# Transformer with attention, gated convolutions, cross-attention and product-key experts

A Trainium2 kernel in Tile, and a series of changes to it. Each change is traced through the code, then its result is given.

The residual stream lives feature-major in `xT`, eight slices of 128 features by 256 tokens, and `residual` and `residual2` add a block's projection to it in place. `Weights.pieces` loads 2048-column weight chunks into `raw` and splits each 1024-column piece into `whi` and `wlo`; `mm3` forms a product from three matmuls on the two halves, while pieces named in `whole` are multiplied unsplit against `h32`. TensorE writes banks of the tags `mm`, `lg`, `pt` and `po`, and ScalarE and VectorE evacuate them. Between the two halves of the model `xT` is turned into its normalized form in place with `final_g` and the row made from `r1`. Tile derives all semaphores and slot waits from the order of accesses, and generators such as `conv_cf` and `topk` trace extra VectorE work through `step`.

## The inputs

The reference program's inputs, by name, type and shape:

~~~text
x: float32 [1, 256, 1024]
c: float32 [1, 1024]
ada_w: float32 [2, 1024, 9216]
ada_b: float32 [2, 9216]
norm_g: float32 [2, 3, 1024]
ffn_w_in: float32 [2, 2, 1024, 5632]
ffn_w_out: float32 [2, 2, 2816, 1024]
a_w_qkv: float32 [1, 1024, 3072]
a_w_o: float32 [1, 1024, 1024]
a_lambda: float32 [1, 4, 64]
a_subln_g: float32 [1, 128]
rel_bias: float32 [32, 8]
kv_ada_w: float32 [1024, 2048]
kv_ada_b: float32 [2048]
kv_norm_g: float32 [1024]
kv_w: float32 [1024, 2048]
fgate_w: float32 [1024, 16]
fgate_b: float32 [16]
b_w_q: float32 [1, 1024, 1024]
b_w_o: float32 [1, 1024, 1024]
final_g: float32 [1024]
mem_2: float32 [1, 256, 1024]
norm_mix_g_2: float32 [1, 1024]
w_in_2: float32 [1, 1024, 7168]
cf_b_pw1_2: float32 [1, 2048]
sc_conv_w_2: float32 [1, 3, 1024]
sc_w_out_2: float32 [1, 1024, 1024]
cf_conv_w_2: float32 [1, 31, 1024]
cf_conv_b_2: float32 [1, 1024]
cf_ln_g_2: float32 [1, 1024]
cf_ln_b_2: float32 [1, 1024]
cf_w_pw2_2: float32 [1, 1024, 1024]
cf_b_pw2_2: float32 [1, 1024]
w_mix_out_2: float32 [1, 1024, 1024]
norm_xa_g_2: float32 [1, 1024]
norm_mem_g_2: float32 [1, 1024]
w_q_2: float32 [1, 1024, 1024]
w_kv_2: float32 [1, 1024, 2048]
w_xo_2: float32 [1, 1024, 1024]
norm_peer_g_2: float32 [1, 1024]
w_peer_q_2: float32 [1, 1024, 2048]
peer_subkeys_2: float32 [1, 2, 128, 128]
peer_u_2: float32 [1, 16384, 1024]
peer_v_2: float32 [1, 16384, 1024]
final_norm_g_2: float32 [1024]
~~~

## The kernel

This version passes the check below. Parts that the changes do not touch are left out, as marked.

~~~python
import math
from contextlib import ExitStack, nullcontext
import numpy as np
import concourse.bass as bass
import concourse.tile as tile
from concourse import mybir
from concourse._compat import with_exitstack
F32 = mybir.dt.float32
F32R = mybir.dt.float32r
BF16 = mybir.dt.bfloat16
U32 = mybir.dt.uint32
AF = mybir.ActivationFunctionType
ALU = mybir.AluOpType
PSUM = bass.MemoryType.PSUM
D = 1024
T = 256
KT = 8
FH = 2816
FKT = FH // 128
TE = T + 2
EPS = 1e-6
BIG = 1e30
NEG = -3.0e38
NB = 32
LAM0 = 0.8 - 0.6 * math.exp(-0.3 * 0)
VEC = {}
# ... lines 27 to 35 left out
NVEC = _n
def t5_bucket(rel):
    n = np.maximum(rel, 0)
    me = NB // 2
    nf = np.maximum(n, 1).astype(np.float32)
    large = me + (np.log(nf / me) / math.log(128 / me) * (NB - me)).astype(np.int32)
    return np.where(n < me, n, np.minimum(large, NB - 1))
@with_exitstack
def forward(ctx: ExitStack, tc: tile.TileContext, io, out, tap=None):
    nc = tc.nc
    pe, act, dve, pool, sync = nc.tensor, nc.scalar, nc.vector, nc.gpsimd, nc.sync
    const = ctx.enter_context(tc.tile_pool(name="const", bufs=1))
    xp = ctx.enter_context(tc.tile_pool(name="xp", bufs=1))
    hp = ctx.enter_context(tc.tile_pool(name="hp", bufs=1))
    ps = ctx.enter_context(tc.tile_pool(name="ps", bufs=4, space=PSUM))
    wkp = [None]
    BANKS = {"mm": 3, "lg": 2, "pt": 1, "po": 2}
    def bank(tag, shape):
        return ps.tile(shape, F32, tag=tag, name=tag, bufs=BANKS[tag])
    def mm_bank(shape):
        return bank("mm", shape)
    def work(tag, shape, dt=F32, bufs=2, pool_=None):
        return (pool_ or wkp[0]).tile(shape, dt, tag=tag, name=tag, bufs=bufs)
    cst = const.tile([128, 4, 128], F32, name="cst")
    vec = const.tile([128, NVEC], F32, name="vec")
    xT = xp.tile([128, KT, T], F32, name="xT")
    ones0 = const.tile([128, 256], F32, name="ones0")
    ones = ones0[:, 0:128]
    eps_c = const.tile([128, 1], F32, name="eps_c")
# ... lines 65 to 68 left out
    def v(name, i=0, n=1):
        c = VEC[name][0] + i
        return vec[:, c:c + n]
    class Weights:
        def __init__(self, pool_, raw_bufs, bufs):
            self.p, self.rb, self.b = pool_, raw_bufs, bufs
            self.raw = None
        def pieces(self, src, n=2048, whole=(), loads=1):
            raw = self.p.tile([128, 2048], F32, tag="raw", name="raw", bufs=self.rb)
            for i in range(loads):
                c = slice(i * n // loads, (i + 1) * n // loads)
                last_load[0] = sync.dma_start(out=raw[:, c], in_=src[:, c])
            o = 0
            while o < n:
                m = min(1024, n - o)
                yield (raw[:, o:o + m],) if o // 1024 in whole else self.split(raw[:, o:o + m], m)
                o += m
        def split(self, r, m):
            hi = self.p.tile([128, 1024], F32R, tag="whi", name="whi", bufs=self.b)
            lo = self.p.tile([128, 1024], F32R, tag="wlo", name="wlo", bufs=self.b)
            act.activation(hi[:, :m], r, AF.Copy)
            dve.tensor_tensor(lo[:, :m], r, hi[:, :m], op=ALU.subtract)
            return hi, lo
    background = []
    gate = [None]
    last_load = [None]
    rate = [1.0, 0.0]
    def step(n=1):
        for _ in range(n):
            while background:
                try:
                    next(background[0])
                    break
                except StopIteration:
                    background.pop(0)
    def tick():
        rate[1] += rate[0]
        while rate[1] >= 1.0:
            rate[1] -= 1.0
            step()
    def mm3(o, a, b, start, stop):
        pe.matmul(o, a[0], b[0], start=start, stop=False)
        pe.matmul(o, a[0], b[1], start=False, stop=False)
        pe.matmul(o, a[1], b[0], start=False, stop=stop)
    def tok(h, k, a=0, b=T):
        return h[0][:, k, a:b], h[1][:, k, a:b]
    def blk(piece, k, n=128):
        return piece[0][:, k * n:(k + 1) * n], piece[1][:, k * n:(k + 1) * n]
    def split_into(pair_hi, pair_lo, src, func=AF.Copy, **kw):
        act.activation(pair_hi, src, func, **kw)
        dve.tensor_tensor(pair_lo, src, pair_hi, op=ALU.subtract)
    class Stat:
        def __init__(self, on_pe=False):
            self.ps = bank("po", [128, 2, 128])
            self.acc = None
            self.k = 0
            self.on_pe = on_pe
        def sum(self, sq, first, last_):
            for t in range(2):
                o, b = (self.ps, ones0) if first and t == 0 else (self.ps[:, t, :], ones)
                pe.matmul(o, sq[:, t * 128:(t + 1) * 128], b, start=first and t == 0,
                          stop=last_ and t == 1, skip_group_check=True)
        def add(self, ap, scale=1.0):
            sq = work("sq", [128, T], bufs=3)
            act.activation(sq, ap, AF.Square, scale=scale)
            self.k += 1
            if self.on_pe:
                self.sum(sq, self.k == 1, self.k == KT)
            elif self.k == KT:
                self.sum(self.acc, True, False)
                self.sum(sq, False, True)
            elif self.acc is None:
                self.acc = sq
            else:
                acc = work("sqa", [128, T], bufs=3)
                pool.tensor_tensor(acc, self.acc, sq, op=ALU.add)
                self.acc = acc
        def rstd(self):
            r = work("rstd", [128, 2], bufs=3)
            act.activation(r, self.ps[:, :, 0], AF.Sqrt, scale=1.0 / D, bias=eps_c)
            dve.reciprocal(r, r)
            return r
        def rstd_after(self, r1):
            r = work("rstd", [128, 2], bufs=3)
            dve.tensor_tensor(r, r1, r1, op=ALU.mult)
            dve.tensor_tensor(r, self.ps[:, :, 0], r, op=ALU.mult)
            act.activation(r, r, AF.Sqrt, scale=1.0 / D, bias=eps_c)
            dve.reciprocal(r, r)
            return r
    def along_row(r):
        o = bank("pt", [128, T])
        for t in range(2):
            pe.matmul(o[:, t * 128:(t + 1) * 128], r[:, t:t + 1].to_broadcast([128, 128]), ident,
                      start=True, stop=True)
        return o
    def h_tiles():
        return (hp.tile([128, KT, TE], F32R, tag="hhi", name="hi"), hp.tile([128, KT, TE], F32R, tag="hlo", name="lo"))
    class Norm:
        def __init__(self, a, b=None, h=None):
            self.a, self.b = a, b
            self.h = h_tiles() if h is None else h
            if b is not None and h is None:
                hi, lo = (t[:, :, T:TE] for t in self.h)
                bb = b.unsqueeze(2).to_broadcast([128, KT, 2])
                act.activation(hi, bb, AF.Copy)
                dve.tensor_tensor(lo, bb, hi, op=ALU.subtract)
        def add(self, k):
            hi, lo = tok(self.h, k)
            act.activation(hi, xT[:, k, :], AF.Copy, scale=self.a[:, k:k + 1])
            dve.scalar_tensor_tensor(lo, xT[:, k, :], self.a[:, k:k + 1], hi, op0=ALU.mult, op1=ALU.subtract)
        def scaled_by(self, st, r=None):
            self.row = along_row(st.rstd() if r is None else r)
            self.row_s = const.tile([128, T], F32, tag="row", name="row", bufs=1)
            act.activation(self.row_s, self.row, AF.Copy)
            return self
# ... lines 184 to 200 left out
        def scale(self, keep=None, r=None):
            row = self.row if r is None else along_row(r)
            for k in range(KT):
                hi, lo = tok(self.h, k)
                t = work("nt", [128, T], bufs=3) if keep is None else keep[:, k, :]
                dve.scalar_tensor_tensor(t, xT[:, k, :], self.a[:, k:k + 1], row, op0=ALU.mult, op1=ALU.mult)
                if self.b is None:
                    split_into(hi, lo, t)
                else:
                    act.activation(hi, t, AF.Identity, bias=self.b[:, k:k + 1])
                    gate[0] = dve.scalar_tensor_tensor(lo, t, self.b[:, k:k + 1], hi, op0=ALU.add, op1=ALU.subtract)
    def fm_pair(p0, p1, h):
        o = [mm_bank([128, T]), mm_bank([128, T])]
        for k in range(KT):
            for oo, pp in zip(o, (p0, p1)):
                mm3(oo, blk(pp, k), tok(h, k), k == 0, k == KT - 1)
        return o
    def fm_one(p, h, h32=None):
        o = mm_bank([128, T])
        for k in range(KT):
            if len(p) == 1:
                pe.matmul(o, p[0][:, k * 128:(k + 1) * 128], h32[:, k, :], start=(k == 0), stop=(k == KT - 1))
                continue
            mm3(o, blk(p, k), tok(h, k), k == 0, k == KT - 1)
        return o
    def proj_fm(W, name, h, consume, c0=0, c1=None, whole=(), h32=None, ahead=None, norm=None, wide=False):
        src = io[name]
        for c in range(c0, src.shape[0] if c1 is None else c1):
            late = (norm is not None) + (norm is not None or wide) if c == c0 else norm is not None and c == c0 + 1
            it = iter(ahead) if ahead and c == c0 else W.pieces(src[c], whole=() if late else whole)
            if norm is not None and c == c0:
                o = norm.pair(next(it), next(it), keep=h32)
            elif late:
                o = fm_pair(next(it), next(it), h)
            else:
                o = (fm_one(p, h, h32) for p in it)
            for i, oo in enumerate(o):
                consume(2 * c + i, oo)
            tick()
    def proj_tm(W, src, h, dst, scale=None):
        o = [mm_bank([128, T]), mm_bank([128, T])]
        it = W.pieces(src)
        for half in range(2):
            p = next(it)
            for kk in range(4):
                k = half * 4 + kk
                for t in range(2):
                    mm3(o[t], tok(h, k, t * 128, t * 128 + 128),
                        blk(p, kk, 256), k == 0, k == KT - 1)
        for t in range(2):
            act.activation(dst[:, t, :], o[t], AF.Copy, scale=1.0 if scale is None else scale[:, t:t + 1])
        tick()
    wsk = ExitStack()
    wp = wsk.enter_context(tc.tile_pool(name="wp", bufs=1))
    wkp[0] = wsk.enter_context(tc.tile_pool(name="wk", bufs=1))
    W = Weights(wp, 3, 4)
    xkv = wsk.enter_context(tc.tile_pool(name="xkv", bufs=1))
    xa_k = xkv.tile([128, KT, T], F32, name="xa_k")
    xa_v = xkv.tile([128, 2, D], F32, name="xa_v")
    first = ExitStack()
    adap = first.enter_context(tc.tile_pool(name="adap", bufs=1))
    msk = ExitStack()
    memp = msk.enter_context(tc.tile_pool(name="memp", bufs=1))
    act.preload_act_table(AF.Sqrt)
    memT = memp.tile([128, KT, T], F32, name="memT")
    for k in (0, 4):
        sync.dma_start(out=memT[:, k:k + 4, :], in_=io["memT"][:, k:k + 4, :])
        if k == 0:
            sync.dma_start(out=vec, in_=io["vec"])
    mods = {}
    def after(ref):
        return tc.issue_after(ref[0].ins) if ref[0] is not None else nullcontext()
    def ada_part(src, chunk0, bias, name):
        acc = const.tile([128, KT], F32, name=f"acc_{name}")
        for c in range(4):
            raw = adap.tile([128, 2, D], F32, tag="araw", name="araw", bufs=2)
            with after(last_load):
                sync.dma_start(out=raw, in_=src[chunk0 + c])
            for i in range(2):
                with after(gate):
                    dve.tensor_tensor_reduce(
                        out=raw[:, i, :], in0=raw[:, i, :], in1=cb, scale=1.0, scalar=0.0,
                        op0=ALU.mult, op1=ALU.add, accum_out=acc[:, 2 * c + i:2 * c + i + 1])
            if c < 3:
                yield
        m = const.tile([128, KT], F32, name=f"mod_{name}")
        dve.tensor_tensor(m, acc, bias, op=ALU.add)
        kind = name[-3:-1]
        if kind == "sc":
            g = v("kv_norm_g", 0, 8) if name[0] == "k" else v(
                "norm_g", (int(name[0]) * 3 + int(name[-1]) - 1) * 8, 8)
            dve.scalar_tensor_tensor(m, m, 1.0, g, op0=ALU.add, op1=ALU.mult)
        elif kind == "gt" and name[-1] != "2":
            dve.tensor_scalar(m, m, 0.5, None, op0=ALU.mult)
        mods[name] = m
        yield
    def ada_all():
        parts = [f"{k}{n}" for n in (1, 2, 3) for k in ("sh", "sc", "gt")]
        for layer in range(2):
            if layer == 1:
                for i, nm in enumerate(("k_sh1", "k_sc1")):
                    yield from ada_part(io["kv_ada"], 4 * i, v("kv_ada_b", 8 * i, 8), nm)
            for i, nm in enumerate(parts):
                yield from ada_part(io[f"ada{layer}"], 4 * i, v("ada_b", 72 * layer + 8 * i, 8),
                                    f"{layer}_{nm}")
    ada = ada_all()
    background.append(ada)
    def mod(name):
        while name not in mods:
            next(ada)
        return mods[name]
    gm_ = v("norm_mem_g_2", 0, 8)
    hm = [memp.tile([128, KT, T], F32R, name=n) for n in ("mhi", "mlo")]
    st = Stat(on_pe=True)
    for k in range(KT):
        st.add(memT[:, k, :])
        hi, lo = tok(hm, k)
        act.activation(hi, memT[:, k, :], AF.Copy, scale=gm_[:, k:k + 1])
        dve.scalar_tensor_tensor(lo, memT[:, k, :], gm_[:, k:k + 1], hi, op0=ALU.mult, op1=ALU.subtract)
    ahead = list(W.pieces(io["w_xk"][0], loads=2))
    sync.dma_start(out=cst, in_=io["cst"])
    cb = adap.tile([128, D], F32, name="cb")
    sync.dma_start(out=cb, in_=bass.AP(tensor=io["c"].tensor, offset=io["c"].offset, ap=[[0, 128], [1, D]]))
    rm = st.rstd()
    act.activation(cb, cb, AF.Silu)
    rm_row = memp.tile([128, T], F32, name="rm_row")
    act.activation(rm_row, along_row(rm), AF.Copy)
    def xa_k_evac(n, o):
        dve.tensor_tensor(xa_k[:, n, :], o, rm_row, op=ALU.mult)
    proj_fm(W, "w_xk", hm, xa_k_evac, wide=True, ahead=ahead)
    sync.dma_start(out=xT, in_=io["xT"])
    for c in range(4):
        proj_tm(W, io["w_xv"][c], hm, xa_v[:, :, c * 256:(c + 1) * 256], scale=rm)
    msk.close()
    rate[0] = 0.6
    st = Stat(on_pe=True)
    for k in range(KT):
        st.add(xT[:, k, :])
    def residual(n, o, s, st, norm):
        dve.scalar_tensor_tensor(xT[:, n, :], o, s, xT[:, n, :], op0=ALU.mult, op1=ALU.add)
        st.add(xT[:, n, :])
        norm.add(n)
    def ffn(f, norm, gate, following, more=None, done=False):
        with tc.tile_pool(name="ff", bufs=1) as fp:
            ghi = fp.tile([128, FKT, T], F32R, name="ghi")
            glo = fp.tile([128, FKT, T], F32R, name="glo")
            src = io[f"ffn_in{f}"]
            h = norm.h
            for j in range(FKT):
                it = W.pieces(src[j])
                if j == 0 and not done:
                    og, ou = norm.pair(next(it), next(it))
                elif j < 2:
                    og, ou = fm_pair(next(it), next(it), h)
                else:
                    og = fm_one(next(it), h)
                    ou = fm_one(next(it), h)
                sg = work("sil", [128, T], bufs=2)
                act.activation(sg, og, AF.Silu)
                pr = work("pr", [128, T], bufs=2)
                dve.tensor_tensor(pr, sg, ou, op=ALU.mult)
                split_into(ghi[:, j, :], glo[:, j, :], pr)
                tick()
            tc.keep_in_program_order(act.preload_act_table(AF.Sqrt))
            s = mod(gate)
            st = Stat()
            nxt = following()
            src = io[f"ffn_out{f}"]
            def stream():
                for c in range(src.shape[0]):
                    for p in W.pieces(src[c]):
                        for k in range(8):
                            yield blk(p, k)
                    tick()
            wb = stream()
            for n in range(KT):
                o = mm_bank([128, T])
                for k in range(FKT):
                    mm3(o, next(wb), (ghi[:, k, :], glo[:, k, :]), k == 0, k == FKT - 1)
                residual(n, o, s[:, n:n + 1], st, nxt)
                if more is not None:
                    more.add(xT[:, n, :], scale=v("final_g", n))
        return st, nxt
    def norm_of(sc, sh):
        return Norm(mod(sc), mod(sh))
    norm = norm_of("0_sc1", "0_sh1")
    norm.scale(r=st.rstd())
    st, norm = ffn(0, norm, "0_gt1", lambda: norm_of("0_sc2", "0_sh2"), done=True)
    if tap:
        tap("x_ffn0", xT)
    rate[0] = 0.4
    with tc.tile_pool(name="aa", bufs=1) as ap_:
        h = norm.scaled_by(st).h
        V = ap_.tile([128, 2, D], F32, name="V")
        TB = ap_.tile([128, 8, 256], F32, name="TB")
        olo = ap_.tile([128, 8, 256], F32R, name="olo")
        qk = {}
        qz = [ap_.tile([128, 2, 256], F32, name=f"qz{i}") for i in range(4)]
        for t in qz:
            pool.memset(t[64:128, 0, :], 0.0)
            pool.memset(t[0:64, 1, :], 0.0)
        def a_q(n, o):
            t = qz[n % 4]
            for m in range(2):
                rows = slice(m * 64, m * 64 + 64)
                act.activation(t[rows, m, :], o[rows, :], AF.Copy, scale=-0.125)
            qk["q", n] = t
        def a_k(n, o):
            t = ap_.tile([128, 256], F32, tag="kT", name="kT", bufs=4)
            act.activation(t, o, AF.Copy)
            qk["k", n] = t
        def a_head(hd, ss):
            qT, kT = qk.pop(("q", hd)), qk.pop(("k", hd))
            e = ap_.tile([128, 2, 384], F32, tag="e", name="e", bufs=2)
            nmx = ap_.tile([128, 4], F32, tag="nmx", name="nmx", bufs=2)
            s = ap_.tile([128, 4], F32, tag="sm", name="sm", bufs=2)
# ... lines 417 to 427 left out
            rs = ap_.tile([128, 4], F32, tag="rs", name="rs", bufs=2)
            dve.reciprocal(rs, s)
            dve.tensor_scalar(rs[:, 2:4], rs[:, 2:4], nlam, None, op0=ALU.mult)
            w = ap_.tile([128, 384], F32, tag="w", name="w", bufs=2)
# ... lines 432 to 438 left out
            wT = ap_.tile([128, 384], F32, tag="wT", name="wT", bufs=2)
# ... lines 440 to 445 left out
            o = ap_.tile([128, 2, 128], F32, tag="on", name="on", bufs=4)
# ... lines 447 to 460 left out
        def a_v(c):
            proj_tm(W, io["a_v"][c], h, V[:, :, c * 256:(c + 1) * 256])
        late = []
        for g in range(4):
            proj_fm(W, "a_q", h, a_q, g, g + 1, norm=norm if g == 0 else None)
            proj_fm(W, "a_k", h, a_k, g, g + 1, wide=(g == 0))
            if g == 0:
                oh = ap_.tile([32, 384], F32, tag="w", name="oh", bufs=2)
                rb = ap_.tile([32, 8], F32, name="rb")
                sync.dma_start(out=oh, in_=io["t5"])
                sync.dma_start(out=rb, in_=io["rel_bias"])
                mrow = ap_.tile([8, 384], F32, tag="wT", name="mrow", bufs=2)
# ... lines 473 to 476 left out
                gneg = ap_.tile([8, 384], F32, tag="w", name="gneg", bufs=2)
                dve.scalar_tensor_tensor(gneg, pf, -1.0, mrow, op0=ALU.mult, op1=ALU.add)
                TF = ap_.tile([128, 8, 256], F32, tag="ohi", name="TF")
# ... lines 480 to 485 left out
                lamb = ap_.tile([128, 4, 64], F32, name="lamb")
                la = io["a_lambda"]
                sync.dma_start(out=lamb, in_=bass.AP(tensor=la.tensor, offset=la.offset, ap=[[0, 128], [64, 4], [1, 64]]))
                lj = ap_.tile([128, 64], F32, name="lj")
                ls = ap_.tile([128, 2], F32, name="ls")
# ... lines 491 to 493 left out
                le = ap_.tile([128, 2], F32, name="le")
                act.activation(le, ls, AF.Exp)
                nlam = ap_.tile([128, 1], F32, name="nlam")
                dve.tensor_tensor(nlam, le[:, 1:2], le[:, 0:1], op=ALU.subtract)
                dve.tensor_scalar(nlam, nlam, -LAM0, None, op0=ALU.add)
                g08 = ap_.tile([128, 1], F32, name="g08")
# ... lines 500 to 504 left out
                ohi = ap_.tile([128, 8, 256], F32R, tag="ohi", name="ohi")
            if g < 3:
                a_v(g + 1)
            ss = ap_.tile([128, 4], F32, tag="ss", name="ss", bufs=2)
# ... lines 509 to 513 left out
            rr = ap_.tile([128, 4], F32, tag="rr", name="rr", bufs=2)
# ... lines 515 to 532 left out
    bp = bsk.enter_context(tc.tile_pool(name="bp", bufs=1))
    kA = bp.tile([128, 16, T], F32, name="kA")
    vB = bp.tile([128, 2, D], F32, name="vB")
    FN = bp.tile([16, T], F32, name="FN")
# ... lines 537 to 539 left out
    with tc.tile_pool(name="kvp", bufs=1) as kp:
        hk = norm.scaled_by(st, r).h
        fg = kp.tile([128, KT, 16], F32, name="fg")
        fgh = kp.tile([128, KT, 16], F32R, name="fgh")
        fgl = kp.tile([128, KT, 16], F32R, name="fgl")
        fb = kp.tile([16, 1], F32, name="fb")
# ... lines 546 to 548 left out
        def k_evac(n, o):
            for i in range(2):
                act.activation(kA[0:64, 2 * n + i, :], o[64 * i:64 * i + 64, :], AF.Copy)
# ... lines 552 to 555 left out
        zb = kp.tile([16, T], F32, name="zb")
        dve.tensor_scalar(zb, z, fb, None, op0=ALU.add)
        az = kp.tile([16, T], F32, name="az")
# ... lines 559 to 562 left out
        lft = kp.tile([128, 2, 16], F32, name="lft")
# ... lines 564 to 571 left out
        FT = kp.tile([16, T], F32, name="FT")
# ... lines 573 to 585 left out
    with tc.tile_pool(name="ba", bufs=1) as ap_:
        h = norm.scaled_by(st).h
        ohi = ap_.tile([128, KT, 256], F32R, name="bohi")
        olo = ap_.tile([128, KT, 256], F32R, name="bolo")
        mask = ap_.tile([128, 256], F32, name="mask")
# ... lines 591 to 593 left out
        qA = ap_.tile([128, 16, T], F32, name="qA")
# ... lines 595 to 597 left out
        def b_q(n, o):
            for i in range(2):
                act.activation(qA[0:64, 2 * n + i, :], o[64 * i:64 * i + 64, :], AF.Copy, scale=-0.125)
        def b_pair(n):
            po = bank("po", [128, 2, 2, 128])
            o = ap_.tile([128, 2, 128], F32, tag="on", name="on", bufs=2)
            cols = slice(n * 128, n * 128 + 128)
            for i in range(2):
# ... lines 606 to 609 left out
                e = ap_.tile([128, 384], F32, tag="e", name="e", bufs=3)
                nmx = ap_.tile([128, 2], F32, tag="nmx", name="nmx", bufs=3)
                s_ = ap_.tile([128, 2], F32, tag="sm", name="sm", bufs=3)
# ... lines 613 to 622 left out
                wT = ap_.tile([128, 384], F32, tag="wT", name="wT", bufs=2)
# ... lines 624 to 647 left out
    gfm = const.tile([128, KT], F32, name="gfm")
# ... lines 649 to 655 left out
    background.clear()
    r1 = st.rstd()
    r12 = st2.rstd_after(r1)
    dve.tensor_tensor(r12, r12, r1, op=ALU.mult)
    def residual2(n, o, st, norm):
        dve.tensor_tensor(xT[:, n, :], o, xT[:, n, :], op=ALU.add)
        st.add(xT[:, n, :])
        norm.add(n)
    with tc.tile_pool(name="cv", bufs=1) as cp:
        h32 = cp.tile([128, KT, T], F32, name="h32")
        h = norm.scaled_by(st, r12).h
        cf = cp.tile([128, KT, 288], F32, name="cf")
        cfc = cp.tile([128, KT, T], F32, name="cfc")
        scx = cp.tile([128, KT, 258], F32, name="scx")
        gsc = cp.tile([128, KT, T], F32, name="gsc")
        gcf = cp.tile([128, KT, T], F32, name="gcf")
        pool.memset(cf[:, :, 0:30], 0.0)
        pool.memset(scx[:, :, 0:2], 0.0)
        ready = [0]
        def conv_cf():
            for i in range(KT):
                while i >= ready[0]:
                    yield
                dve.tensor_scalar(cfc[:, i, :], cf[:, i, 0:T], v("cf_conv_w_2", i * 31), v("cf_conv_b_2", i),
                                  op0=ALU.mult, op1=ALU.add)
                for j in range(1, 31):
                    dve.scalar_tensor_tensor(cfc[:, i, :], cf[:, i, j:j + T], v("cf_conv_w_2", i * 31 + j),
                                             cfc[:, i, :], op0=ALU.mult, op1=ALU.add)
                    yield
        held = {}
        def cf_evac(n, o):
            i = n // 2
            if n % 2 == 0:
                held["a"] = o
                return
            sg = work("sil", [128, T], bufs=2)
            act.activation(sg, o, AF.Sigmoid, bias=v("cf_b_pw1_2", 8 + i))
            dve.scalar_tensor_tensor(cf[:, i, 30:30 + T], held["a"], v("cf_b_pw1_2", i), sg,
                                     op0=ALU.add, op1=ALU.mult)
            ready[0] = i + 1
            step(4)
        def scx_evac(n, o):
            i = n // 2
            if n % 2 == 0:
                t = work("pr", [128, T], bufs=2)
                act.activation(t, o, AF.Copy)
                held["c"] = t
                return
            dve.tensor_tensor(scx[:, i, 2:2 + T], held["c"], o, op=ALU.mult)
            step(6)
        yhi = cp.tile([128, KT, T], F32R, tag="phi", name="yhi", bufs=2)
        ylo = cp.tile([128, KT, T], F32R, tag="plo", name="ylo", bufs=2)
        def scb_evac(i, o):
            t = cp.tile([128, T], F32, tag="sct", name="sct", bufs=2)
            dve.tensor_scalar(t, scx[:, i, 0:T], v("sc_conv_w_2", i * 3), None, op0=ALU.mult)
            for j in (1, 2):
                dve.scalar_tensor_tensor(t, scx[:, i, j:j + T], v("sc_conv_w_2", i * 3 + j), t,
                                         op0=ALU.mult, op1=ALU.add)
            dve.tensor_tensor(t, t, o, op=ALU.mult)
            split_into(yhi[:, i, :], ylo[:, i, :], t)
            step(4)
        def gate_evac(n, o):
            act.activation((gsc if n < 8 else gcf)[:, n % 8, :], o, AF.Sigmoid)
            step(4)
        conv = conv_cf()
        background.append(conv)
        proj_fm(W, "w_cf", h, cf_evac, norm=norm, h32=h32)
        row = along_row(r1)
        for k in range(KT):
            dve.scalar_tensor_tensor(xT[:, k, :], xT[:, k, :], v("final_g", k), row, op0=ALU.mult, op1=ALU.mult)
        if tap:
            tap("x_first", xT)
        proj_fm(W, "w_scx", h, scx_evac, whole=(1,), h32=h32)
        proj_fm(W, "w_scb", h, scb_evac, whole=(1,), h32=h32)
        proj_fm(W, "w_gate", h, gate_evac, whole=(1,), h32=h32)
        def sc_out(n, o):
            dve.tensor_tensor(gsc[:, n, :], gsc[:, n, :], o, op=ALU.mult)
            step(4)
        proj_fm(W, "sc_w_out", (yhi, ylo), sc_out)
        for _ in conv:
            pass
        background.clear()
        pm = bank("po", [128, T])
        for i in range(KT):
            pe.matmul(pm, ones, cfc[:, i, :], start=(i == 0), stop=(i == KT - 1))
        mu = cp.tile([128, T], F32, name="mu")
        act.activation(mu, pm, AF.Copy, scale=1.0 / D)
        st = Stat(on_pe=True)
        for i in range(KT):
            dve.tensor_tensor(cfc[:, i, :], cfc[:, i, :], mu, op=ALU.subtract)
            st.add(cfc[:, i, :])
        r = along_row(st.rstd())
        chi = cp.tile([128, KT, T], F32R, tag="phi", name="chi", bufs=2)
        clo = cp.tile([128, KT, T], F32R, tag="plo", name="clo", bufs=2)
        for i in range(KT):
            t = work("nt", [128, T], bufs=3)
            dve.tensor_tensor(t, cfc[:, i, :], r, op=ALU.mult)
            act.activation(cfc[:, i, :], t, AF.Silu, scale=v("cf_ln_g_2", i), bias=v("cf_ln_b_2", i))
            split_into(chi[:, i, :], clo[:, i, :], cfc[:, i, :])
        mhi = cp.tile([128, KT, T], F32R, tag="phi", name="mhi", bufs=2)
        mlo = cp.tile([128, KT, T], F32R, tag="plo", name="mlo", bufs=2)
        def pw2(n, o):
            dve.scalar_tensor_tensor(gcf[:, n, :], o, v("cf_b_pw2_2", n), gcf[:, n, :], op0=ALU.add, op1=ALU.mult)
            dve.tensor_tensor(gcf[:, n, :], gcf[:, n, :], gsc[:, n, :], op=ALU.add)
            split_into(mhi[:, n, :], mlo[:, n, :], gcf[:, n, :])
        proj_fm(W, "cf_w_pw2", (chi, clo), pw2, wide=True)
        st = Stat()
        tc.keep_in_program_order(act.preload_act_table(AF.Sqrt))
        norm = Norm(v("norm_xa_g_2", 0, 8))
        proj_fm(W, "w_mix_out", (mhi, mlo), lambda n, o: residual2(n, o, st, norm), wide=True)
    if tap:
        tap("x_conv", xT)
    h = norm.scaled_by(st).h
    with tc.tile_pool(name="xa", bufs=1) as ap_:
        pw = ctx.enter_context(tc.tile_pool(name="pw", bufs=1, side="right"))
        ohi = ap_.tile([128, KT, 256], F32R, name="xohi")
        olo = ap_.tile([128, KT, 256], F32R, name="xolo")
        qs = {}
        def x_q(n, o):
            t = ap_.tile([128, 256], F32, tag="qT", name="qT", bufs=4)
            act.activation(t, o, AF.Copy, scale=1.0 / 16)
            qs[n] = t
        def x_head(hd):
# ... lines 779 to 783 left out
            nmx = ap_.tile([128, 2], F32, tag="nmx", name="nmx", bufs=2)
            dve.tensor_reduce(nmx, lg, axis=mybir.AxisListType.X, op=ALU.max, negate=True)
            e = ap_.tile([128, 2, T], F32, tag="e", name="e", bufs=2)
            s_ = ap_.tile([128, 2], F32, tag="sm", name="sm", bufs=2)
# ... lines 788 to 796 left out
            wT = ap_.tile([128, 2, T], F32, tag="wT", name="wT", bufs=2)
            act.activation(wT, pt, AF.Copy)
            po = bank("po", [128, 2, T])
            for d in range(2):
                c = hd * 256 + d * 128
                for m in range(2):
                    pe.matmul(po[:, d, :], xa_v[:, m, c:c + 128], wT[:, m, :], start=(m == 0), stop=(m == 1))
            act.activation(ohi[:, 2 * hd:2 * hd + 2, :], po, AF.Copy)
            dve.tensor_tensor(olo[:, 2 * hd:2 * hd + 2, :], po, ohi[:, 2 * hd:2 * hd + 2, :], op=ALU.subtract)
        for g in range(4):
            proj_fm(W, "w_q_2", h, x_q, g, g + 1, norm=norm if g == 0 else None, wide=(g == 1))
            x_head(g)
        st = Stat()
        tc.keep_in_program_order(act.preload_act_table(AF.Sqrt))
        norm = Norm(v("norm_peer_g_2", 0, 8))
        proj_fm(W, "w_xo", (ohi, olo), lambda n, o: residual2(n, o, st, norm))
    if tap:
        tap("x_xa", xT)
    h = norm.scaled_by(st).h
    wsk.close()
    NI = 128
    MID = 64
    NWH = 0
    with tc.tile_pool(name="pe0", bufs=1) as p0:
        W = Weights(pw, 2, 3)
        S0 = p0.tile([128, MID, T], F32, name="S0")
        sel3 = p0.tile([128, 3, T], F32, name="sel3")
        def experts_u(e0, e1, evac, h32=None):
            for c in range(e0 // 2, e1 // 2):
                for i, p in enumerate(W.pieces(io["peer_u"][c], whole=(1,) if h32 is not None and c < NWH else ())):
                    evac(2 * c + i, fm_one(p, h, h32))
        with tc.tile_pool(name="tk", bufs=1) as tk:
            wkp[0] = tk
            sk = tk.tile([128, 2, 128], F32, name="sk")
            sync.dma_start(out=sk, in_=io["subkeys"])
            h32 = tk.tile([128, KT, T], F32, name="h32")
            SC = tk.tile([128, 2, 16, 128], F32, name="SC")
            tops = tk.tile([128, 2, 16, 16], F32, name="tops")
            topi = tk.tile([128, 2, 16, 16], U32, name="topi")
            todo = []
            def q_evac(n, o):
                q = tk.tile([128, T], F32, tag="pq", name="pq", bufs=2)
                act.activation(q, o, AF.Copy)
                pss = bank("lg", [128, 2, 128])
                for t in range(2):
                    pe.matmul(pss[:, t, :], q[:, t * 128:(t + 1) * 128], sk[:, n % 2, :], start=True, stop=True)
                act.activation(SC[:, :, n, :], pss, AF.Copy)
                todo.append(n)
                step(1)
            def top16(src, val, idx):
                dve.max(out=val[:, 0:8], in_=src)
                dve.max_index(out=idx[:, 0:8], in_max=val[:, 0:8], in_values=src)
                dve.match_replace(out=src, in_to_replace=val[:, 0:8], in_values=src, imm_value=NEG)
                dve.max(out=val[:, 8:16], in_=src)
                dve.max_index(out=idx[:, 8:16], in_max=val[:, 8:16], in_values=src)
            def topk():
                for n in range(16):
                    while n not in todo:
                        yield
                    for t in range(2):
                        top16(SC[:, t, n, :], tops[:, t, n, :], topi[:, t, n, :])
                        yield
                iot = iota[:, 0:16].unsqueeze(1).unsqueeze(1).to_broadcast([128, 8, 16, 16])
                for t in range(2):
                    tv = tops[:, t].rearrange("p (h w) k -> p h w k", w=2)
                    ca = tk.tile([128, 8, 112], F32, tag="ca", name="ca", bufs=1)
                    for a0, a1, nb, c0 in ((0, 4, 16, 0), (4, 16, 4, 64)):
                        sh = [128, 8, a1 - a0, nb]
                        dve.tensor_tensor(
                            ca[:, :, c0:c0 + (a1 - a0) * nb].rearrange("p h (a b) -> p h a b", b=nb),
                            tv[:, :, 0, a0:a1].unsqueeze(3).to_broadcast(sh),
                            tv[:, :, 1, 0:nb].unsqueeze(2).to_broadcast(sh), op=ALU.add)
                    yield
                    fs = tk.tile([128, 8, 16], F32, tag="fs", name="fs", bufs=1)
                    fi = tk.tile([128, 8, 16], U32, tag="fi", name="fi", bufs=1)
                    for hd in range(8):
                        top16(ca[:, hd, :], fs[:, hd, :], fi[:, hd, :])
                        yield
                    topf = tk.tile([128, 16, 16], F32, tag="topf", name="topf", bufs=1)
                    dve.tensor_copy(topf, topi[:, t])
                    bits = tk.tile([128, 4, 8, 16], U32, tag="bits", name="bits", bufs=1)
                    for n, (op, c) in enumerate(((ALU.logical_shift_right, 4), (ALU.logical_shift_right, 2),
                                                 (ALU.bitwise_and, 12), (ALU.bitwise_and, 3))):
                        dve.tensor_scalar(bits[:, n], fi, c, None, op0=op)
                    ab = tk.tile([128, 2, 8, 16], F32, tag="ab", name="ab", bufs=1)
                    dve.scalar_tensor_tensor(ab[:, 0], bits[:, 1], -12.0, bits[:, 0], op0=ALU.add, op1=ALU.max)
                    dve.tensor_scalar(ab[:, 1], fi, 64.0, None, op0=ALU.is_lt)
                    dve.tensor_tensor(ab[:, 1], ab[:, 1], bits[:, 2], op=ALU.mult)
                    dve.tensor_tensor(ab[:, 1], ab[:, 1], bits[:, 3], op=ALU.add)
                    yield
                    res = tk.tile([128, 3, 128], F32, tag="res", name="res", bufs=1)
                    tf = topf.rearrange("p (h w) k -> p h w k", w=2)
                    for which in range(2):
                        eq = tk.tile([128, 8, 16, 16], F32, tag="eq", name="eq", bufs=1)
                        sh = [128, 8, 16, 16]
                        dve.tensor_tensor(eq, ab[:, which].unsqueeze(3).to_broadcast(sh), iot, op=ALU.is_equal)
                        yield
                        dve.tensor_tensor(eq, eq, tf[:, :, which, :].unsqueeze(2).to_broadcast(sh), op=ALU.mult)
                        yield
                        dve.tensor_reduce(res[:, which, :], eq.rearrange("p h k a -> p (h k) a"),
                                          axis=mybir.AxisListType.X, op=ALU.add)
                        yield
                    gt = res[:, 2, :].rearrange("p (a b) -> p a b", a=8)
                    dve.tensor_tensor(gt, fs, fs[:, :, 0:1].to_broadcast([128, 8, 16]), op=ALU.subtract)
                    act.activation(gt, gt, AF.Exp)
                    gs = tk.tile([128, 8], F32, tag="gs", name="gs", bufs=1)
                    dve.tensor_reduce(gs, gt, axis=mybir.AxisListType.X, op=ALU.add)
                    dve.reciprocal(gs, gs)
                    dve.tensor_tensor(gt, gt, gs.unsqueeze(2).to_broadcast([128, 8, 16]), op=ALU.mult)
                    yield
                    pt = bank("pt", [128, 3, 128])
                    for i in range(3):
                        pe.transpose(pt[:, i, :], res[:, i, :], ident)
                    act.activation(sel3[:, :, t * 128:(t + 1) * 128], pt, AF.Copy)
                    yield
            tkg = topk()
            background.append(tkg)
            proj_fm(W, "w_peer_q", h, q_evac, norm=norm, whole=(1,), h32=h32)
            def evac0(i, o):
                act.activation(S0[:, i, :], o, AF.Gelu)
                step(1)
            experts_u(0, MID, evac0, h32)
            for _ in tkg:
                pass
            background.clear()
            if tap:
                tap("sel3", sel3)
        with tc.tile_pool(name="pe1", bufs=1) as p1:
            wkp[0] = p1
            S1 = p1.tile([128, NI - MID, T], F32, name="S1")
            def group(g, m):
                pg = bank("lg", [128, 4, 128])
                for j in range(4):
                    t = 4 * g + j
                    A = p1.tile([128, 128], F32, tag="va", name="ohA", bufs=4)
                    B = p1.tile([128, 128], F32, tag="vb", name="ohB", bufs=4)
# ... lines 933 to 965 left out
            xtok = hp.tile([128, 2, D], F32, tag="hhi", name="xtok")
# ... lines 967 to 973 left out
            for c in range(NI // 2):
                for i, p in enumerate(W.pieces(io["peer_v"][c])):
                    e = 2 * c + i
                    a = S0[:, e, :] if e < MID else S1[:, e - MID, :]
                    for t in range(2):
                        ph = p1.tile([128, 128], F32R, tag="va", name="vph", bufs=4)
                        pl = p1.tile([128, 128], F32R, tag="vb", name="vpl", bufs=4)
# ... lines 981 to 985 left out
            fin = W.p.tile([128, 2048], F32, tag="raw", name="fin", bufs=2)[:, :D]
# ... lines 987 to 989 left out
            for t in range(2):
                y = W.p.tile([128, D], F32, tag=("whi", "wlo")[t], name="y", bufs=3)
                s2 = p1.tile([128, 4], F32, tag="s2", name="s2", bufs=2)
                jk = W.p.tile([128, 2048], F32, tag="raw", name="jk", bufs=2)
# ... lines 994 to 1004 left out
def _cols(a):
    a = np.asarray(a)
    return np.ascontiguousarray(a.reshape(-1, 128).T)
def _fm(w):
    n = w.shape[1]
    a = w.reshape(8, 128, n // 256, 2, 128).transpose(2, 1, 3, 0, 4)
    return np.ascontiguousarray(a).reshape(n // 256, 128, 2048)
def _tm(w):
    n = w.shape[1]
    a = w.reshape(8, 128, n // 256, 256).transpose(2, 1, 0, 3)
    return np.ascontiguousarray(a).reshape(n // 256, 128, 2048)
def _pairs(a, b):
    k, n = a.shape
    w = np.stack([a.reshape(k, n // 128, 128), b.reshape(k, n // 128, 128)], axis=2)
    return w.reshape(k, 2 * n)
def _ffn_out(w):
    a = w.reshape(FKT, 128, 8, 128).transpose(2, 0, 1, 3).reshape(8 * FKT // 16, 16, 128, 128)
    return np.ascontiguousarray(a.transpose(0, 2, 1, 3)).reshape(8 * FKT // 16, 128, 2048)
def _ada(w):
    n = w.shape[1]
    return np.ascontiguousarray(w.reshape(D, n // 256, 2, 128).transpose(1, 3, 2, 0))
# ... lines 1026 to 1078 left out
def program(arrays):
    import concourse.bacc as bacc
    nc = bacc.Bacc("TRN2", target_bir_lowering=False, num_devices=1)
    io = {n: nc.dram_tensor(n, a.shape, mybir.dt.from_np(a.dtype), kind="ExternalInput").ap()
          for n, a in arrays.items()}
    out = nc.dram_tensor("out", (T, D), F32, kind="ExternalOutput").ap()
    with tile.TileContext(nc) as tc:
        forward(tc, io, out)
    return nc
def kernel(**inputs):
    from concourse.bass_utils import run_bass_kernel_spmd
    arrays = layout(inputs)
    nc = program(arrays)
    r = run_bass_kernel_spmd(nc, [arrays], core_ids=[0])
    return r.results[0]["out"].reshape(1, T, D)
~~~

## The check

Each version is built for the chip and then run in the instruction-level simulator with its race detector on. The run must end, and the outputs must be finite and agree with the reference within bounds. A version can fail by a data race (a PSUM bank conflict among them), a semaphore race, a deadlock, NaN or inf, wrong values, a read of memory that it has not written, or a refusal by the build. The simulator fills memory that was never written with NaN and refuses most reads of bytes that still belong to an earlier tile. Tile gives a tile its slot at its first write; tiles of one tag take their slots in the order in which the code first writes them, while other ready work may be reordered; a deadlock over slots is found when the kernel is built.

## Change 1, to the kernel above

~~~diff
--- before.py
+++ after.py
@@ -731,7 +731,6 @@
         def sc_out(n, o):
             dve.tensor_tensor(gsc[:, n, :], gsc[:, n, :], o, op=ALU.mult)
             step(4)
-        proj_fm(W, "sc_w_out", (yhi, ylo), sc_out)
         for _ in conv:
             pass
         background.clear()
@@ -752,8 +751,14 @@
             dve.tensor_tensor(t, cfc[:, i, :], r, op=ALU.mult)
             act.activation(cfc[:, i, :], t, AF.Silu, scale=v("cf_ln_g_2", i), bias=v("cf_ln_b_2", i))
             split_into(chi[:, i, :], clo[:, i, :], cfc[:, i, :])
+        proj_fm(W, "sc_w_out", (yhi, ylo), sc_out)
         mhi = cp.tile([128, KT, T], F32R, tag="phi", name="mhi", bufs=2)
         mlo = cp.tile([128, KT, T], F32R, tag="plo", name="mlo", bufs=2)
+        row = along_row(r1)
+        for k in range(KT):
+            dve.scalar_tensor_tensor(xT[:, k, :], xT[:, k, :], v("final_g", k), row, op0=ALU.mult, op1=ALU.mult)
+        if tap:
+            tap("x_first", xT)
         def pw2(n, o):
             dve.scalar_tensor_tensor(gcf[:, n, :], o, v("cf_b_pw2_2", n), gcf[:, n, :], op0=ALU.add, op1=ALU.mult)
             dve.tensor_tensor(gcf[:, n, :], gcf[:, n, :], gsc[:, n, :], op=ALU.add)
@@ -816,7 +821,7 @@
     wsk.close()
     NI = 128
     MID = 64
-    NWH = 0
+    NWH = 12
     with tc.tile_pool(name="pe0", bufs=1) as p0:
         W = Weights(pw, 2, 3)
         S0 = p0.tile([128, MID, T], F32, name="S0")
~~~

The change moves the `sc_w_out` projection below the `chi`/`clo` loop, places a `final_g` and `r1` row scaling of `xT` after it, and sets `NWH` to 12. Two things are to be checked: whether `sc_w_out` reads `yhi` and `ylo` before `mhi` and `mlo` take their slots, and whether `xT` is scaled by `final_g` and the `r1` row exactly once before `residual2`.

The tag `phi` has `bufs=2`: `yhi` takes one slot and `chi` the other, and `plo` does the same for `ylo` and `clo`. `mhi` gets a slot at its first write, which is in `pw2` under `proj_fm(W, "cf_w_pw2", (chi, clo), pw2, wide=True)`. The moved `sc_w_out` call is traced before that, so the third `phi` tile waits until its matmuls have read `yhi`. `gsc` also receives its factor before `pw2` reads it. The first place holds.

For `xT`, the block after `proj_fm(W, "w_cf", ...)` is still there: eight in-place `dve.scalar_tensor_tensor` instructions multiply each slice by `v("final_g", k)` and `row`, with `row = along_row(r1)`. The added block repeats the same eight on the same slices, with the same `r1`, and no line in between takes the first factor out.

Each element of `xT` therefore reaches `residual2` as x·g²·r1² where the kernel needs x·g·r1. `residual2` adds the mixer output to that, both `st.add` and `norm.add` read the sum, and every later block works on a wrong stream.

Verdict: it gives wrong values.

Result: the version gave wrong values.

~~~text
output 0 (1, 256, 1024): relative error 1.162e+00 (under 2e-2 is asked for); farthest at (0, 143, 658): -24.445104598999023 for 23.567123413085938
~~~

## Change 2, to the kernel above

~~~diff
--- before.py
+++ after.py
@@ -720,14 +720,10 @@
         conv = conv_cf()
         background.append(conv)
         proj_fm(W, "w_cf", h, cf_evac, norm=norm, h32=h32)
-        row = along_row(r1)
-        for k in range(KT):
-            dve.scalar_tensor_tensor(xT[:, k, :], xT[:, k, :], v("final_g", k), row, op0=ALU.mult, op1=ALU.mult)
-        if tap:
-            tap("x_first", xT)
         proj_fm(W, "w_scx", h, scx_evac, whole=(1,), h32=h32)
         proj_fm(W, "w_scb", h, scb_evac, whole=(1,), h32=h32)
-        proj_fm(W, "w_gate", h, gate_evac, whole=(1,), h32=h32)
+        proj_fm(W, "w_gate", h, gate_evac, 0, 4, whole=(1,), h32=h32)
+        proj_fm(W, "w_gate", h, gate_evac, 4, 8)
         def sc_out(n, o):
             dve.tensor_tensor(gsc[:, n, :], gsc[:, n, :], o, op=ALU.mult)
             step(4)
@@ -816,7 +812,7 @@
     wsk.close()
     NI = 128
     MID = 64
-    NWH = 0
+    NWH = 4
     with tc.tile_pool(name="pe0", bufs=1) as p0:
         W = Weights(pw, 2, 3)
         S0 = p0.tile([128, MID, T], F32, name="S0")
~~~

The change takes out the block that scales `xT` after `w_cf`, runs `w_gate` as two calls of which the second splits every piece, and sets `NWH` to 4. Two things are to be checked: whether `xT` carries `final_g` and the `r1` row when `residual2` adds to it, and whether the two `w_gate` calls together fill every slice of `gsc` and `gcf`.

`residual2` runs `dve.tensor_tensor(xT[:, n, :], o, xT[:, n, :], op=ALU.add)`, so it takes `xT` as it finds it. The conv branch is fed by `norm.scaled_by(st, r12)`, and `r12` comes from `rstd_after(r1)`, which multiplies its sum by r1 squared: that branch is normalized as if the stream already carried `r1`. The stream itself got that factor, and `final_g`, only in the eight in-place instructions that the diff deletes. No other printed line writes either factor into `xT`.

So `xT` reaches `residual2` as raw x instead of x·g·r1. The mixer output is added at the wrong relative size per token and per feature. The next norm divides by one number per token, so it cannot restore `final_g` or the balance, and the wrong stream goes on to the output.

The `w_gate` calls are in order. Chunks 0 to 3 give `n` 0 to 7, which `gate_evac` sends to `gsc`; chunks 4 to 7 give `n` 8 to 15, which go to `gcf` at `n % 8`. The second call has no `whole`, so `fm_one` takes the `mm3` path on `h`.

Verdict: it gives wrong values.

Result: the version gave wrong values.

~~~text
output 0 (1, 256, 1024): relative error 1.258e+00 (under 2e-2 is asked for); farthest at (0, 92, 695): -18.884702682495117 for 28.61441993713379
~~~

## Change 3, to the kernel above

~~~diff
--- before.py
+++ after.py
@@ -816,7 +816,7 @@
     wsk.close()
     NI = 128
     MID = 64
-    NWH = 0
+    NWH = 8
     with tc.tile_pool(name="pe0", bufs=1) as p0:
         W = Weights(pw, 2, 3)
         S0 = p0.tile([128, MID, T], F32, name="S0")
~~~

The change sets `NWH` to 8, so that `experts_u` multiplies the second piece of its first eight chunks unsplit against `h32`. Two things are to be checked: whether every slice of `h32` holds the same normalized activations as `h` before `fm_one` reads it, and whether each `raw` tile keeps its slot until the matmuls that read it directly have finished.

`proj_fm(W, "w_peer_q", h, q_evac, norm=norm, whole=(1,), h32=h32)` passes `keep=h32` to `norm.pair` for its first chunk. `topk` walks 16 outputs, so there are eight chunks; `late` is set for chunks 0 and 1 only. In chunks 2 to 7 the second piece is already unsplit, and `fm_one` reads `h32[:, k, :]` for all eight `k`, whatever `NWH` is. The kernel above passes with those reads, so `h32` is full and agrees with `h`. No printed line writes it afterwards, and `experts_u(0, MID, evac0, h32)` runs with `tk` still open. The first place holds.

`Weights(pw, 2, 3)` gives `raw` two slots. In chunks 0 to 7 the second piece is `(raw[:, 1024:2048],)`, read by eight matmuls of 128 columns. They count as accessors of the tile, so a later load into its slot waits for them. They themselves need only their own load, `h32` and one of three `mm` banks, which earlier ScalarE evacuations free, so no wait points forward. Each such chunk also takes one `whi`/`wlo` pair instead of two. Slices 1, 3, up to 15 of `S0` get the same product in F32.

Verdict: it passes the check.

Result: the version passed the check.

## Change 4, on top of change 3

~~~diff
--- before.py
+++ after.py
@@ -87,17 +87,22 @@
             hi = self.p.tile([128, 1024], F32R, tag="whi", name="whi", bufs=self.b)
             lo = self.p.tile([128, 1024], F32R, tag="wlo", name="wlo", bufs=self.b)
             act.activation(hi[:, :m], r, AF.Copy)
-            dve.tensor_tensor(lo[:, :m], r, hi[:, :m], op=ALU.subtract)
+            last_split[0] = dve.tensor_tensor(lo[:, :m], r, hi[:, :m], op=ALU.subtract)
             return hi, lo
     background = []
     gate = [None]
     last_load = [None]
+    last_split = [None]
+    paced = [False]
     rate = [1.0, 0.0]
+    def after(ref):
+        return tc.issue_after(ref[0].ins) if ref[0] is not None else nullcontext()
     def step(n=1):
         for _ in range(n):
             while background:
                 try:
-                    next(background[0])
+                    with after(last_split) if paced[0] else nullcontext():
+                        next(background[0])
                     break
                 except StopIteration:
                     background.pop(0)
@@ -268,8 +273,6 @@
         if k == 0:
             sync.dma_start(out=vec, in_=io["vec"])
     mods = {}
-    def after(ref):
-        return tc.issue_after(ref[0].ins) if ref[0] is not None else nullcontext()
     def ada_part(src, chunk0, bias, name):
         acc = const.tile([128, KT], F32, name=f"acc_{name}")
         for c in range(4):
@@ -277,7 +280,7 @@
             with after(last_load):
                 sync.dma_start(out=raw, in_=src[chunk0 + c])
             for i in range(2):
-                with after(gate):
+                with after(last_split):
                     dve.tensor_tensor_reduce(
                         out=raw[:, i, :], in0=raw[:, i, :], in1=cb, scale=1.0, scalar=0.0,
                         op0=ALU.mult, op1=ALU.add, accum_out=acc[:, 2 * c + i:2 * c + i + 1])
@@ -673,15 +676,17 @@
         pool.memset(scx[:, :, 0:2], 0.0)
         ready = [0]
         def conv_cf():
-            for i in range(KT):
-                while i >= ready[0]:
+            for i0 in range(0, KT, 2):
+                while i0 + 1 >= ready[0]:
                     yield
-                dve.tensor_scalar(cfc[:, i, :], cf[:, i, 0:T], v("cf_conv_w_2", i * 31), v("cf_conv_b_2", i),
-                                  op0=ALU.mult, op1=ALU.add)
-                for j in range(1, 31):
-                    dve.scalar_tensor_tensor(cfc[:, i, :], cf[:, i, j:j + T], v("cf_conv_w_2", i * 31 + j),
-                                             cfc[:, i, :], op0=ALU.mult, op1=ALU.add)
-                    yield
+                for j in range(31):
+                    for i in (i0, i0 + 1):
+                        w, o = v("cf_conv_w_2", i * 31 + j), cfc[:, i, :]
+                        if j == 0:
+                            dve.tensor_scalar(o, cf[:, i, 0:T], w, v("cf_conv_b_2", i), op0=ALU.mult, op1=ALU.add)
+                            continue
+                        dve.scalar_tensor_tensor(o, cf[:, i, j:j + T], w, o, op0=ALU.mult, op1=ALU.add)
+                        yield
         held = {}
         def cf_evac(n, o):
             i = n // 2
@@ -707,7 +712,7 @@
         ylo = cp.tile([128, KT, T], F32R, tag="plo", name="ylo", bufs=2)
         def scb_evac(i, o):
             t = cp.tile([128, T], F32, tag="sct", name="sct", bufs=2)
-            dve.tensor_scalar(t, scx[:, i, 0:T], v("sc_conv_w_2", i * 3), None, op0=ALU.mult)
+            act.activation(t, scx[:, i, 0:T], AF.Copy, scale=v("sc_conv_w_2", i * 3))
             for j in (1, 2):
                 dve.scalar_tensor_tensor(t, scx[:, i, j:j + T], v("sc_conv_w_2", i * 3 + j), t,
                                          op0=ALU.mult, op1=ALU.add)
@@ -752,8 +757,14 @@
             dve.tensor_tensor(t, cfc[:, i, :], r, op=ALU.mult)
             act.activation(cfc[:, i, :], t, AF.Silu, scale=v("cf_ln_g_2", i), bias=v("cf_ln_b_2", i))
             split_into(chi[:, i, :], clo[:, i, :], cfc[:, i, :])
+        proj_fm(W, "sc_w_out", (yhi, ylo), sc_out)
         mhi = cp.tile([128, KT, T], F32R, tag="phi", name="mhi", bufs=2)
         mlo = cp.tile([128, KT, T], F32R, tag="plo", name="mlo", bufs=2)
+        row = along_row(r1)
+        for k in range(KT):
+            dve.scalar_tensor_tensor(xT[:, k, :], xT[:, k, :], v("final_g", k), row, op0=ALU.mult, op1=ALU.mult)
+        if tap:
+            tap("x_first", xT)
         def pw2(n, o):
             dve.scalar_tensor_tensor(gcf[:, n, :], o, v("cf_b_pw2_2", n), gcf[:, n, :], op0=ALU.add, op1=ALU.mult)
             dve.tensor_tensor(gcf[:, n, :], gcf[:, n, :], gsc[:, n, :], op=ALU.add)
@@ -816,20 +827,18 @@
     wsk.close()
     NI = 128
     MID = 64
-    NWH = 8
     with tc.tile_pool(name="pe0", bufs=1) as p0:
         W = Weights(pw, 2, 3)
         S0 = p0.tile([128, MID, T], F32, name="S0")
         sel3 = p0.tile([128, 3, T], F32, name="sel3")
-        def experts_u(e0, e1, evac, h32=None):
+        def experts_u(e0, e1, evac):
             for c in range(e0 // 2, e1 // 2):
-                for i, p in enumerate(W.pieces(io["peer_u"][c], whole=(1,) if h32 is not None and c < NWH else ())):
-                    evac(2 * c + i, fm_one(p, h, h32))
+                for i, p in enumerate(W.pieces(io["peer_u"][c])):
+                    evac(2 * c + i, fm_one(p, h))
         with tc.tile_pool(name="tk", bufs=1) as tk:
             wkp[0] = tk
             sk = tk.tile([128, 2, 128], F32, name="sk")
             sync.dma_start(out=sk, in_=io["subkeys"])
-            h32 = tk.tile([128, KT, T], F32, name="h32")
             SC = tk.tile([128, 2, 16, 128], F32, name="SC")
             tops = tk.tile([128, 2, 16, 16], F32, name="tops")
             topi = tk.tile([128, 2, 16, 16], U32, name="topi")
@@ -909,13 +918,14 @@
                         pe.transpose(pt[:, i, :], res[:, i, :], ident)
                     act.activation(sel3[:, :, t * 128:(t + 1) * 128], pt, AF.Copy)
                     yield
+            paced[0] = True
             tkg = topk()
             background.append(tkg)
-            proj_fm(W, "w_peer_q", h, q_evac, norm=norm, whole=(1,), h32=h32)
+            proj_fm(W, "w_peer_q", h, q_evac, norm=norm)
             def evac0(i, o):
                 act.activation(S0[:, i, :], o, AF.Gelu)
                 step(1)
-            experts_u(0, MID, evac0, h32)
+            experts_u(0, MID, evac0)
             for _ in tkg:
                 pass
             background.clear()
~~~

The change orders background work behind `last_split`, interleaves `conv_cf` in pairs, adds an `sc_w_out` call and an `xT` scaling after the `chi`/`clo` loop, and drops the unsplit expert path. Two things are to be checked: whether `conv_cf` applies all 31 taps to every `cfc` slice, and whether `gsc` takes the `sc_w_out` factor and `xT` the `final_g` factor exactly once.

`conv_cf` now takes slices `i0` and `i0 + 1` together once `ready[0]` is at least `i0 + 2`. For each pair `j` runs over `range(31)`: tap 0 is the `dve.tensor_scalar` that starts the slice, and taps 1 to 30 accumulate. Four pairs cover eight slices, `ready[0]` is 8 after `w_cf`, and `for _ in conv` drains the rest. The convolution is complete.

The version it starts from still has `proj_fm(W, "sc_w_out", (yhi, ylo), sc_out)` ahead of `for _ in conv`, and its own `xT` scaling after `w_cf`. Neither is deleted. `sc_out` multiplies in place, `gsc[:, n, :]` by `o`, so the second call makes `gsc` the gate times s·s where it should be the gate times s. `pw2` adds that to `gcf`, and the mixer input is wrong.

The second fault follows: the repeated eight `dve.scalar_tensor_tensor` instructions bring `xT` to x·g²·r1² instead of x·g·r1. The `gsc` fault enters first, since `pw2` reads it before `residual2` reads `xT`. `residual2` then adds a wrong projection to a wrong stream, and the output carries both.

Verdict: it gives wrong values.

Result: the version gave wrong values.

~~~text
output 0 (1, 256, 1024): relative error 1.324e+00 (under 2e-2 is asked for); farthest at (0, 163, 566): 29.63669204711914 for -21.555797576904297
~~~
